# A change to a kernel

A Trainium2 kernel in raw Bass. Each change is traced through the code before it is run; then its result is given, and at the end why.

## The inputs

From the reference program:

~~~python
D_MODEL = 1024
BATCH = 1
SEQ = 256
DEPTH = 2
HEAD_DIM = 64
HEADS_PER_GROUP = 8
DILATION_GROUPS = ((128, 1), (512, 4), (2048, 16))
N_GROUPS = len(DILATION_GROUPS)
N_ATTN_HEADS = N_GROUPS * HEADS_PER_GROUP
QKV_WIDTH = N_ATTN_HEADS * HEAD_DIM
ATTN_OUT = HEADS_PER_GROUP * HEAD_DIM
CONV_WIDTH = D_MODEL
CONV_K = 3
D_FF = ((8 * D_MODEL // 3) + 127) // 128 * 128
IN_WIDTH = 3 * QKV_WIDTH + 3 * CONV_WIDTH + 2 * D_MODEL
NUM_BUCKETS = 32
MAX_DISTANCE = 2048
BLOCK = 128
N_SUB = 3
EPS = 1e-6
NEG_INF = -1e30
DEPTH_2 = 1
CHUNK = 64
N_HEADS = 16
N_KV_HEADS = 4
WINDOW = 128
WINDOW_CHUNKS = WINDOW // CHUNK
N_BUCKETS = 32
MAX_DISTANCE_2 = 128
LRU_WIDTH = D_MODEL
LRU_BLOCKS = 16
LRU_BLOCK = LRU_WIDTH // LRU_BLOCKS
CONV_WIDTH_2 = 4
LRU_C = 8.0
D_FF_2 = 2816
RMS_EPS = 1e-6
Q_W = N_HEADS * HEAD_DIM
KV_W = N_KV_HEADS * HEAD_DIM
IN_W = Q_W + 2 * KV_W + 2 * LRU_WIDTH
N_BRANCHES = 2
NEG_INF_2 = -1e30
_drawn_inputs = setup_inputs
def setup_inputs(seed=0):
    out = dict(first_inputs(seed))
    for name, value in second_inputs(seed + 1).items():
        if name != "x":
            out[name + "_2"] = value
    return out
def setup_inputs(seed=0):
    import zlib
    import numpy as np
    out = dict(_drawn_inputs(seed))
    spreads = {}
    factors = {'rg_a_b_2': 4.374, 'attn_sinks_2': 8.0, 'ffn2_post_g_2': 3.552}
    for name, (base, spread) in spreads.items():
        noise = np.random.default_rng([zlib.crc32(name.encode()), seed]).standard_normal(out[name].shape)
        drawn = base * np.exp(spread * noise) if base else spread * noise
        out[name] = __import__('jax').numpy.asarray(drawn.astype(out[name].dtype))
    for name, factor in factors.items():
        out[name] = (out[name] * factor).astype(out[name].dtype)
    return out
~~~

## The kernel

This version passes the check below. Parts that the changes do not touch are left out, as marked.

~~~python
import itertools
import math
from contextlib import ExitStack
import concourse.bass as bass
from concourse import mybir
F32 = mybir.dt.float32
F32R = mybir.dt.float32r
ALU = mybir.AluOpType
ACT = mybir.ActivationFunctionType
AX = mybir.AxisListType.X
P = 128
T = 256
D = 1024
KC = D // P
FF = 2816
UC = 256
# ... lines 17 to 22 left out
ADA_UNITS = 3 * D // UC
# ... lines 24 to 26 left out
NORMS = len(STAGES)
PAIRS = 8
# ... lines 29 to 34 stand in the diff
V_ADA = 0
V_NORM = 72
# ... lines 37 to 42 left out
V_BA = 344
V_BX = 352
# ... lines 45 to 77 left out
SLOT, PREV, RAW_FULL = slot_tables()
# ... lines 79 to 105 left out
def stat_events():
# ... lines 107 to 116 left out
    return {e: i for i, e in enumerate(ev)}
STAT = stat_events()
# ... lines 119 to 125 stand in the diff
        return "act", sum(by_act(*q) for q in tiles) + j + 1
    return "dve", sum(4 - by_act(*q) for q in tiles) + j - by_act(Aq, t) + 1
# ... lines 128 to 132 left out
def build(nc, a, out):
    ctx = ExitStack()
    with ctx:
        def sb(name, shape, dt=F32, where=None):
            return (where or ctx).enter_context(nc.sbuf_tensor(name, shape, dt))
        def sem(name):
            return ctx.enter_context(nc.semaphore(name))
        scr1 = nc.dram_tensor("bias_lines_1", (COPIES, 41 * 256), F32, kind="Internal").ap()
        scr2 = nc.dram_tensor("bias_lines_2", (16, 384), F32, kind="Internal").ap()
        scr_x = nc.dram_tensor("rows_in_order", (T, D), F32, kind="Internal").ap()
        scr_v = nc.dram_tensor("values_in_order", (T, UC), F32, kind="Internal").ap()
        raw = sb("raw", [P, 4, 2048])
        with ExitStack() as r:
            early = sb("early", [P, 6, 2048], F32, r)
        hi = sb("hi", [P, 3, 2048], F32R)
# ... lines 148 to 150 left out
        nl, nh = nn[:, 0, :, :], nn[:, 1, :, :]
        acc = sb("acc", [P, 3 * D])
        cH = sb("cH", [P, KC, T], F32R)
        cL = sb("cL", [P, KC, T], F32R)
        gate_b = sb("gate_b", [P, D])
        f1 = sb("f1", [P, 512])
        f2 = sb("f2", [P, 512])
        f3 = sb("f3", [P, 512])
        oH1 = sb("oH1", [P, 4, T], F32R)
# ... lines 160 to 166 stand in the diff
        z8 = sb("z8", [P, KC])
        rstd = sb("rstd", [P, len(STAT)])
# ... lines 169 to 178 left out
            S = sb("S", [P, 2, 768], F32, r)
# ... lines 180 to 183 left out
        with ExitStack() as r:
# ... lines 185 to 187 left out
            modt = sb("modt", [P, 16], F32, r)
            nsc = sb("nsc", [P, KC], F32, r)
# ... lines 190 to 220 left out
        with ExitStack() as r:
            xn_a = sb("xn_a", [P, D], F32, r)
# ... lines 223 to 229 stand in the diff
        xc, gl, ra, ig, lt, lw = (acc[:, i * 512:(i + 1) * 512] for i in range(6))
        S2 = S[:, :, 0:2 * 257]
        B2 = B[:, :, 0:2 * 257].rearrange("p r (g n) -> p r g n", g=2)
        def gate_home2(kind, j):
            return f2 if kind == "gc" else f3 if j % 2 else f1
# ... lines 235 to 251 left out
        def parts_of(n):
            c = SLOT[n]
            return (hi[:, c, :], lo[:, c, :]) if c < 3 else (w3[:, 0, :], w3[:, 1, :])
        hs = f3[:, :].rearrange("p (t f) -> p t f", t=2)
        sg = f1[:, :].rearrange("p (t f) -> p t f", t=2)
        PA = ctx.enter_context(nc.psum_tensor("PA", [P, 1024], F32))
        PB = ctx.enter_context(nc.psum_tensor("PB", [P, 1024], F32))
# ... lines 259 to 265 stand in the diff
        PT = PB[:, 0:768]
        PT1 = PB[:, :].rearrange("p (e b q) -> p b e q", e=2, b=8)
# ... lines 268 to 275 stand in the diff
        def pair(i):
            return PB if i % 2 else PA
        def turned(i):
            return pair(i)[:, :].rearrange("p (t x) -> p t x", t=2)[:, :, 0:UC].rearrange("p t (f q) -> p t f q", f=2)
        def by_tile(h):
            return h.rearrange("p f (t q) -> p t f q", t=2)
# ... lines 282 to 288 stand in the diff
        sil_done, h32_done, hT_done = sem("sil_done"), sem("h32_done"), sem("hT_done")
        hH_done, hL_done = sem("hH_done"), sem("hL_done")
        x_in, x_done, sq_done, std_done = sem("x_in"), sem("x_done"), sem("sq_done"), sem("std_done")
        xn_done, tn_done, ua_done, ud_done = sem("xn_done"), sem("tn_done"), sem("ua_done"), sem("ud_done")
        nh_done, nl_done = sem("nh_done"), sem("nl_done")
        rs_done = sem("rs_done")
        gc_done = sem("gc_done")
        mod_done, mods_rdy = sem("mod_done"), sem("mods_rdy")
# ... lines 297 to 311 left out
        const_done, rowsT, vec_done, cs_done = sem("const_done"), sem("rowsT"), sem("vec_done"), sem("cs_done")
# ... lines 313 to 321 left out
        ada_v = a["ada_w"].rearrange("l (k p) f -> l p k f", p=P)
# ... lines 323 to 361 left out
        def in_order(v, Aq, t):
            return v[..., t::2] if Aq == 7 else v[..., t * P:(t + 1) * P]
# ... lines 364 to 369 left out
        @block.sync
        def _(sp):
# ... lines 372 to 385 stand in the diff
                p, u = unit
                n = ada_no(p, u)
                src = ada_v[p // 3][:, :, (p % 3) * 3 * D + u * UC:(p % 3) * 3 * D + (u + 1) * UC]
                if n in TWICE:
                    if n == TWICE[0]:
                        sp.wait_ge(lines_out, LINES_OUT)
                    else:
                        sp.wait_ge(ada_used, TWICE[0] + 1)
# ... lines 394 to 400 stand in the diff
            def ffn(s, g_v, u_v, d_v):
                b = BASE[s]
                mid, end = ffn_ada(s)
                def up(i, kh):
# ... lines 405 to 410 stand in the diff
                up(1, 1)
                load(b + down_unit(0), d_v[0])
                for i in range(NG - 2):
                    up(i + 2, 0)
# ... lines 415 to 429 left out
            def mixer(s, l):
# ... lines 431 to 441 left out
                for n in range(12):
                    c = 3 * QKV + n % 3 * D + n // 3 * UC
                    load(b + 18 + n, win_v[l][:, :, c:c + UC])
                    if n + 12 in MIX_ADA:
                        load_ada(mix_ada(s)[MIX_ADA.index(n + 12) + 1])
# ... lines 447 to 454 stand in the diff
                ffn(3 * l + 2, wg_v[2 * l + 1], wu_v[2 * l + 1], wd_v[2 * l + 1])
            ffn(6, *[v[0] for v in ffn2_v[0]])
            for n, c in enumerate([5, 4, 0, 6, 1, 10, 7, 2, 11, 8, 3, 12, 9]):
                load(BASE[7] + n, win2_v[0][:, :, c * UC:(c + 1) * UC])
            load(BASE[7] + 13, wgate2_v[0][:, :, D:D + UC])
            load(BASE[7] + 14, win2_v[0][:, :, 13 * UC:14 * UC])
# ... lines 461 to 464 left out
            for t in range(2):
                for h in range(2):
                    sp.wait_ge(x_done, x_ready(8, t, h))
                    sp.dma_start(out[t * P:(t + 1) * P, h * 512:(h + 1) * 512], x[:, t, h * 512:(h + 1) * 512])\
                        .then_inc(out_full, 16)
            sp.wait_ge(out_full, 64)
        @block.gpsimd
        def _(gp):
            gp.memset(ident[:, :], 0.0).then_inc(const_done, 1)
            gp.memset(ones[:, :], 1.0).then_inc(const_done, 1)
            gp.memset(eps[:, 0:1], EPS).then_inc(const_done, 1)
            gp.memset(eps[:, 1:2], 4 * EPS).then_inc(const_done, 1)
            gp.memset(z8[:, :], 0.0).then_inc(const_done, 1)
            gp.memset(cpad[:, :, 0:4], 0.0).then_inc(const_done, 1)
            gp.wait_ge(const_done, 6)
            gp.memset(relt1[32:33, :], 1.0).then_inc(const_done, 1)
            gp.wait_ge(const_done, 7)
            gp.affine_select(out=ident[:, :], in_=ident[:, :], compare_op=ALU.not_equal, fill=1.0,
                             base=0, pattern=[[-1, P]], channel_multiplier=1).then_inc(const_done, 1)
            def load_gate(s):
                if s:
                    gp.wait_ge(x_done, x_ready(s - 1, 1, 1))
                if s < 6:
                    l, sub = divmod(s, 3)
                    src = a["ada_b"][l:l + 1, sub * 3 * D + 2 * D:sub * 3 * D + 3 * D]
                else:
                    src = a[("ffn1_post_g_2", "mix_post_g_2", "ffn2_post_g_2")[s - 6]]
                gp.dma_start(gate_b[:, :], src.to_broadcast([P, D])).then_inc(gb_full, 16)
            gp.wait_ge(hi_done, 2)
# ... lines 494 to 499 left out
            gp.dma_start(sinks[:, :], a["attn_sinks_2"].to_broadcast([P, 16])).then_inc(sink_full, 16)
            gp.wait_ge(lines_out, LINES_OUT)
            def load_bias(n, free):
                gp.wait_ge(*free)
                src = bass.AP(scr2.tensor, 2 * n * 384, [[1, P], [384, 2], [1, 256]])
                gp.dma_start(B2[:, n % 2, :, 1:257], src).then_inc(b_full[n % 2], 16)
# ... lines 506 to 556 left out
        def _(act):
            A = nc.scalar.activation
            def split(n):
                act.wait_ge(raw_full[n % 3], RAW_FULL[n])
                if PREV[n] >= 0:
                    act.wait_ge(unit_done, finished(PREV[n]))
                A(parts_of(n)[0], raw_of(n), ACT.Copy).then_inc(hi_done, 1)
            def after(n):
                act.wait_ge(unit_done, finished(n))
            def ones_wide():
                A(ones_w[:, :], ident[:, :], ACT.Identity, scale=0.0, bias=1.0).then_inc(ones_rdy, 1)
            def gate_high(p):
                act.wait_ge(ada_used, ada_no(p, 11) + 1)
                A(gate_hi, acc[:, 2 * D:3 * D], ACT.Copy).then_inc(gate_h, 1)
            sums = itertools.count(1)
            def row_first(e, source, ready, k):
# ... lines 573 to 576 left out
                A(rowsq[:, E, 2:3], rowsq[:, E, 0:1], ACT.Identity, scale=k / D,
                  bias=eps[:, (0 if k == 1.0 else 1):(1 if k == 1.0 else 2)]).then_inc(sq_done, 1)
# ... lines 579 to 594 left out
            def next_stats(s, t):
                norm_x(s + 1, t, lambda h: act.wait_ge(x_done, x_ready(s, t, h, True)))
            def half_of(t):
                return lambda h: x[:, t, h * 512:(h + 1) * 512]
            def norm_x(Aq, t, ready):
                row_std(("n", Aq, t), half_of(t), ready, 1.0)
            def apply(Aq, t, between=None):
                ub = norm_tiles(Aq)[1]
# ... lines 603 to 609 stand in the diff
                    return A(ub[:, c, :], PC[:, t * D + c * P:t * D + (c + 1) * P], ACT.Identity,
                             scale=gain[:, c:c + 1], bias=(z8 if shift is None else shift)[:, c:c + 1])
                def high(j):
                    who, count = evicted(Aq, t, j)
                    act.wait_ge(ua_done if who == "act" else ud_done, count)
                    A(in_order(nh[:, 2 * j:2 * j + 2, :], Aq, t), ub[:, 2 * j:2 * j + 2, :], ACT.Copy)\
                        .then_inc(nh_done, 1)
                evict(0)
                evict(1).then_inc(ua_done, 1)
                evict(2)
                high(0)
                evict(3).then_inc(ua_done, 1)
                if by_act(Aq, t) == 4:
                    act.wait_ge(tn_done, 4 * Aq + 2 * t + 2)
                    evict(4)
                high(1)
                if between is not None:
                    between()
                if by_act(Aq, t) == 4:
                    evict(5).then_inc(ua_done, 1)
                    evict(6)
                high(2)
# ... lines 632 to 637 stand in the diff
                    for t in range(2):
                        next_stats(s, t)
                        if t == 0:
                            act.wait_ge(mod_rowed, Aq)
                            A(acc[:, 0:512], MOD_ROWS, ACT.Copy).then_inc(mod_copied, 1)
# ... lines 643 to 733 left out
            def exps(s):
                act.wait_ge(lg_done, AT2 + s + 1)
                for e in range(2):
                    i = A(logits2(s)[:, e, :], logits2(s)[:, e, :], ACT.Exp,
                          bias=negm[:, s % 4, e:e + 1], accum_out=ssum[:, s % 4, e:e + 1])
                i.then_inc(ex_done, 1)
            def pair_weights_out(l, n):
# ... lines 741 to 743 left out
                A(pT1[:, :].rearrange("p (b e q) -> p b e q", b=8, e=2), PT1, ACT.Copy).then_inc(pt_done, 1)
# ... lines 745 to 750 left out
            def chunk_high(n, c, oH):
                act.wait_ge(av_done, 2 * n + 2)
                A(oH[:, c, :], OB, ACT.Copy).then_inc(oh_done, 1)
            def tail(s, at, units, banks, to_gate, gbias, mH, m32, n0, *per_chunk):
                b = BASE[s] + at
                for n, (kind, j) in enumerate(units):
# ... lines 757 to 764 left out
                    if kind in ("ga", "gc"):
                        dst = to_gate(kind, j)
                        if gbias is None:
                            A(dst[:, :], banks[n], ACT.Tanh, scale=0.5).then_inc(sg_done, 1)
# ... lines 769 to 774 left out
                    elif kind == "yc":
                        act.wait_ge(m32_done, n0 + j + 1)
                        A(mH[:, 2 * j:2 * j + 2, :].rearrange("p c t -> p (c t)"), m32[:, :], ACT.Copy,
                          scale=0.5).then_inc(mH_done, 1)
                    if last:
                        split(b + n + 4)
                    elif kind != "yc":
                        split(b + n + 3)
                A(spare[:, :], eps[:, 0:1], ACT.Sqrt)
            def mixer_behind(s):
                def behind():
                    split(BASE[s] + 2)
# ... lines 787 to 792 stand in the diff
            A(cs[:, :], PA[:, 512:512 + KC], ACT.Silu).then_inc(cs_done, 1)
            act.dma_start(rows[0:72, 0, :], a["ada_b"][0].rearrange("(r f) -> r f", f=P)).then_inc(in_full, 16)
# ... lines 795 to 799 left out
            for n, name in enumerate(("ffn1_pre_g_2", "ffn1_post_g_2", "mix_pre_g_2", "mix_post_g_2",
# ... lines 801 to 803 left out
            act.dma_start(rows[48:80, 2, :], a["conv_w_2"].rearrange("l s (r f) -> (l s r) f", f=P)).then_inc(in_full, 16)
            for n, name in enumerate(("conv_b_2", "rg_a_b_2", "rg_x_b_2", "lru_lambda_2")):
# ... lines 806 to 820 stand in the diff
            A(lamk[:, 1, :], lamk[:, 0, :], ACT.Exp, scale=-1.0).then_inc(lam_a, 1)
            act.wait_ge(lam_a, 2)
# ... lines 823 to 830 stand in the diff
                b = BASE[s]
                for n in range(6):
# ... lines 833 to 839 left out
                for n in range(12):
                    after(b + 6 + n)
                    A((k1 if n % 2 else q1)[:, n // 2 * 2:n // 2 * 2 + 2, :],
                      both[n % 3].rearrange("p (c e t) -> p c e t", c=2, e=2)[:, :, 1, :], ACT.Copy).then_inc(qa_done, 1)
# ... lines 844 to 850 left out
                for j in range(4):
# ... lines 852 to 858 left out
                    A(f1[:, :], prod[0], ACT.Copy).then_inc(cv_act, 1)
                    split(c + 3)
                    after(c + 1)
                    A(f2[:, :], prod[1], ACT.Copy).then_inc(cv_act, 1)
# ... lines 863 to 916 left out
            def recurrent_gates(j):
# ... lines 918 to 920 left out
                for m in range(2):
                    c = 2 * j + m
                    A(ra[:, m * T:(m + 1) * T], RA[:, m * T:(m + 1) * T], ACT.Tanh, scale=0.5,
                      bias=vec[:, V_BA + c:V_BA + c + 1])
                    g = A(ig[:, m * T:(m + 1) * T], RX[:, m * T:(m + 1) * T], ACT.Tanh, scale=0.5,
                          bias=vec[:, V_BX + c:V_BX + c + 1])
# ... lines 927 to 941 left out
            for hu in range(2 * len(SPREAD)):
                c, u = chunk_of(hu), hu // 2 - 1
                j, i = divmod(hu - 2, 6)
                if i == 4 and 0 <= j < 4:
# ... lines 946 to 948 left out
                    A(gl, prod[(1, 0, 1, 0)[j]], ACT.Copy).then_inc(gc_done, 1)
# ... lines 950 to 986 left out
        def _(dve):
            V = nc.vector
            def split(n):
                dve.wait_ge(hi_done, n + 1)
                h, l = parts_of(n)
                V.tensor_tensor(l, raw_of(n), h.bitcast(F32), ALU.subtract).then_inc(lo_done, 1)
# ... lines 993 to 999 stand in the diff
                else:
# ... lines 1001 to 1003 left out
            def gate_low(p):
                dve.wait_ge(gate_h, p + 1)
                V.tensor_tensor(gate_lo, acc[:, 2 * D:3 * D], gate_hi.bitcast(F32), ALU.subtract).then_inc(gate_l, 1)
            def ada_unit(col, w, done):
                o = acc[:, col:col + UC]
                V.tensor_scalar(o, w[:, 0, :], cs[:, 0:1], None, ALU.mult)
                for k in range(1, KC):
                    dve.drain()
                    i = V.scalar_tensor_tensor(o, w[:, k, :], cs[:, k:k + 1], o, ALU.mult, ALU.add)
                i.then_inc(done, 1)
            def ada(unit):
# ... lines 1015 to 1017 left out
                if n in TWICE:
                    dve.wait_ge(ada_full2, (TWICE.index(n) + 1) * 16)
                    ada_unit(unit[1] * UC, ada_b, ada_used)
                else:
                    dve.wait_ge(raw_full[3], ada_full(n) * 16)
# ... lines 1023 to 1041 stand in the diff
                V.tensor_tensor(gate_b[:, 0:512], PB[:, 0:512], gate_b[:, 0:512], ALU.add)
                V.tensor_tensor(gate_b[:, 512:1024], PB[:, 512:1024], gate_b[:, 512:1024], ALU.add)\
                    .then_inc(gate_rdy, 1)
            def recip(e):
# ... lines 1046 to 1050 left out
                dve.drain()
                return rstd[:, E:E + 1]
            def normed(Aq, t):
                xn = norm_tiles(Aq)[0]
                rs = recip(("n", Aq, t))
                if t:
                    dve.wait_ge(tn_done, 4 * Aq + 2)
                elif Aq == 1:
                    dve.wait_ge(lines_out, LINES_OUT)
                for h in range(2):
                    V.tensor_scalar(xn[:, h * 512:(h + 1) * 512], x[:, t, h * 512:(h + 1) * 512], rs, None, ALU.mult)\
                        .then_inc(xn_done, 1)
            def apply(Aq, t):
                ub = norm_tiles(Aq)[1]
                gain, shift = gains(Aq)
                dve.wait_ge(tn_done, 4 * Aq + 2 * t + 2)
                for c in range(4, KC):
                    src = PC[:, t * D + c * P:t * D + (c + 1) * P]
                    if shift is None:
                        i = V.tensor_scalar(ub[:, c, :], src, gain[:, c:c + 1], None, ALU.mult)
                    else:
                        i = V.tensor_scalar(ub[:, c, :], src, gain[:, c:c + 1], shift[:, c:c + 1], ALU.mult, ALU.add)
                    if c % 2:
                        i.then_inc(ud_done, 1)
                        lows(Aq, t, (c // 2 - 2,))
                dve.drain()
                lows(Aq, t, (2, 3))
            def lows(Aq, t, pairs):
                ub = norm_tiles(Aq)[1]
                for j in pairs:
                    dve.wait_ge(nh_done, Aq * 8 + t * 4 + j + 1)
                    V.tensor_tensor(in_order(nl[:, 2 * j:2 * j + 2, :], Aq, t), ub[:, 2 * j:2 * j + 2, :],
                                    in_order(nh[:, 2 * j:2 * j + 2, :], Aq, t).bitcast(F32), ALU.subtract)\
                        .then_inc(nl_done, 1)
            def add_gated(s, t, halves=(0, 1)):
                for h in halves:
                    xh = x[:, t, h * 512:(h + 1) * 512]
                    d_ready(dve, s, t, h)
                    dve.drain()
                    V.tensor_tensor(f1[:, :], PC[:, t * D + h * 512:t * D + (h + 1) * 512],
                                    gate_b[:, h * 512:(h + 1) * 512], ALU.mult)
                    dve.drain()
                    V.scalar_tensor_tensor(xh, f1[:, :], 1.0 if STAGES[s] == "mix1" else 0.5, xh,
                                           ALU.mult, ALU.add).then_inc(x_done, 1)
# ... lines 1095 to 1263 left out
            def pair_logits(l, n):
# ... lines 1265 to 1276 left out
                dve.drain()
                V.reduce_max(negm[:, n % 4, :], S1[:, :].rearrange("p (i k) -> p i k", i=2), AX, negate=True)\
                    .then_inc(lg_done, 1)
            def pair_normalise(l, n):
                dve.wait_ge(ex_done, l * PAIRS + n + 1)
                V.reciprocal(rinv[:, :], ssum[:, n % 4, :])
                dve.drain()
# ... lines 1284 to 1291 left out
            def tail(s, at, units, banks, to_gate, mH, mL, m32, ya, wide, n0, sg0, ada_, *per_chunk):
                sgn = sg0
                b = BASE[s] + at
                for n, (kind, j) in enumerate(units):
# ... lines 1296 to 1310 left out
                    else:
                        dve.wait_ge(sg_done, sgn)
                        V.scalar_tensor_tensor(m32[:, :], to_gate("gc", j)[:, :], 1.0, banks[n], ALU.add, ALU.mult)
                        dve.drain()
# ... lines 1315 to 1319 left out
                        V.scalar_tensor_tensor(mL[:, 2 * j:2 * j + 2, :].rearrange("p c t -> p (c t)"), m32[:, :], 0.5,
                                               mH[:, 2 * j:2 * j + 2, :].rearrange("p c t -> p (c t)").bitcast(F32),
                                               ALU.mult, ALU.subtract).then_inc(mL_done, 1)
                        dve.wait_ge(mL_done, n0 + j + 1)
# ... lines 1324 to 1350 stand in the diff
                V.memset(lines[0:8, 0:5, 0:127], NEG)
                dve.wait_ge(lines_mm, 1)
                V.tensor_copy(lines[0:8, 0, 127:255], PC[0:8, 512 + 128:512 + 384:2])
                V.tensor_copy(lines[0:8, 1:4, 127:255],
                              PC[0:8, 0:1536].rearrange("p (g n) -> p g n", g=3)[:, :, 127:383:2])
                V.tensor_copy(lines[0:8, 4, 127:255], PC[0:8, 512 + 126:512 + 382:2])
                V.tensor_copy(lines[0:16, 5, :], PC[0:16, 1536:1920])
                dve.drain().then_inc(lines_sb, 1)
                dve.wait_ge(lam_a, 4)
                V.tensor_scalar(lamk[:, 4, :], lamk[:, 1, :], 1.0, None, ALU.add)
                dve.drain()
                V.tensor_scalar(lamk[:, 5, :], lamk[:, 4, :], -1.0, None, ALU.add)
                dve.drain()
                V.tensor_tensor(lamk[:, 5, :], lamk[:, 1, :], lamk[:, 5, :], ALU.subtract)
                V.reciprocal(lamk[:, 0, :], lamk[:, 4, :])
                dve.drain()
                V.tensor_tensor(lamk[:, 5, :], lamk[:, 5, :], lamk[:, 0, :], ALU.mult)
                V.tensor_tensor(lamk[:, 2, :], lamk[:, 2, :], lamk[:, 3, :], ALU.add)
                dve.drain()
                V.tensor_tensor(lamk[:, 2, :], lamk[:, 2, :], lamk[:, 5, :], ALU.add)
                dve.drain()
# ... lines 1372 to 1374 left out
                dve.drain()
            def mixer(s, l):
                b = BASE[s]
                V.tensor_copy(cwl[:, :], vec[:, l * 24 + V_CONV:l * 24 + V_CONV + 24])
                for n in range(18):
                    if n == 12:
                        gates_in(s)
                    if n >= 6:
                        dve.wait_ge(qa_done, l * 12 + n - 5)
                        o = (k1 if n % 2 else q1)[:, (n - 6) // 2 * 2:(n - 6) // 2 * 2 + 2, :]
                        V.tensor_tensor(o, both[n % 3].rearrange("p (c e t) -> p c e t", c=2, e=2)[:, :, 0, :], o,
                                        ALU.add).then_inc(qk_done, 1)
# ... lines 1387 to 1393 left out
                def conv(j, taps):
                    for tap in taps:
                        if tap:
                            dve.drain()
# ... lines 1398 to 1447 left out
            def ffn_change(s, late, behind):
                def early():
# ... lines 1450 to 1514 left out
            def taps2(j, taps):
                for tap in taps:
                    dve.drain()
# ... lines 1518 to 1523 left out
            for hu in range(2 * len(SPREAD)):
# ... lines 1525 to 1537 left out
                if i == 4 and 1 <= j < 4:
                    lru(j - 1, 3)
                    dve.drain()
# ... lines 1541 to 1556 left out
        def _(pe):
            MM = nc.tensor.matmul
            def arrive(n):
                pe.wait_ge(lo_done, n + 1)
            def mm3(o, n, c0, w, xh, xl, first, last):
                wh, wl = parts_of(n)
                MM(o, wh[:, c0:c0 + w], xl, start=first, stop=False, skip_group_check=True)
                MM(o, wl[:, c0:c0 + w], xh, start=False, stop=False, skip_group_check=True)
                return MM(o, wh[:, c0:c0 + w], xh, start=False, stop=last, skip_group_check=True)
            def tok3(o, n, c0, w, xh, xl, first, last):
                wh, wl = parts_of(n)
                MM(o, xl, wh[:, c0:c0 + w], start=first, stop=False, skip_group_check=True)
# ... lines 1569 to 1575 stand in the diff
                for kk in range(nk):
                    i = mm3(o[:, m * T:(m + 1) * T], n, kk * cw + m * P, P, xh[:, kk, :], xl[:, kk, :],
                            kk == 0, kk == nk - 1)
                return i
            def unit(n, o, xh, xl, nk=KC, cw=UC):
# ... lines 1581 to 1584 left out
            def unit_both(n, o):
                arrive(n)
                wh, wl = parts_of(n)
                for m in range(2):
                    for kk in range(KC):
# ... lines 1590 to 1592 left out
                        i = MM(o[:, m * 512:m * 512 + T], wl[:, c], nh[:, kk, :], start=False, stop=kk == KC - 1,
                               skip_group_check=True)
# ... lines 1595 to 1613 left out
            def mod_rows(p):
                pe.wait_ge(ada_used, ada_no(p, 7) + 1)
# ... lines 1616 to 1620 left out
            def mod_turn(p):
# ... lines 1622 to 1624 left out
                i.then_inc(mod_done, 1)
# ... lines 1626 to 1633 left out
            def turn_x(Aq, t):
                bare = Aq - 1 in BARE
                src = x[:, t, :] if bare else norm_tiles(Aq)[0]
                for h in range(2):
                    if bare:
                        pe.wait_ge(x_done, x_ready(Aq - 1, t, h, True))
                    else:
                        pe.wait_ge(xn_done, 4 * Aq + 2 * t + h + 1 - (4 if Aq > 6 else 0))
                    for c in range(4 * h, 4 * h + 4):
                        i = nc.tensor.transpose(PC[:, t * D + c * P:t * D + (c + 1) * P], src[:, c * P:(c + 1) * P],
                                                ident[:, :])
                    i.then_inc(tn_done, 1)
            def ffn(s, fo, first=None):
# ... lines 1647 to 1652 stand in the diff
                    elif kh:
                        m.then_inc(gu0_done, 1)
# ... lines 1655 to 1659 left out
                def down(i, t, h):
# ... lines 1661 to 1663 left out
                    for f in range(2):
                        m = tok3(PC[:, t * D + h * 512:t * D + (h + 1) * 512], n, f * D + h * 512, 512,
                                 tile_of(hid(cH, i), f, t), tile_of(hid(cL, i), f, t), i == 0 and f == 0, i == NG - 1 and f == 1)
                    if (t, h) == (1, 1):
# ... lines 1668 to 1677 stand in the diff
                    if i == 7 and s < 6:
                        pe.wait_ge(gate_rdy, s + 1)
                    up(i, 0, 0)
                    up(i, 0, 1)
# ... lines 1682 to 1783 left out
            def tail(s, at, units, banks, oH, oL, wide_, first_units, nka, taken, first_yc=None):
                for n, (kind, j) in enumerate(units):
# ... lines 1786 to 1790 left out
                    elif kind == "ya" and wide_:
                        arrive(k)
                        for m in range(4):
                            for kk in range(nka):
                                if m == 0 and kk in (0, nka - 1):
                                    pe.wait_ge(ol_done, taken - (1 if kk == 0 else 0))
# ... lines 1797 to 1806 left out
            def out_proj(s, mH, mL, n0):
                b = BASE[s] + UNITS[STAGES[s]] - 4
                def part(j, t):
                    arrive(b + j)
                    pe.wait_ge(mL_done, n0 + j + 1)
                    for h in range(2):
                        for kk in range(2):
                            m = tok3(PC[:, t * D + h * 512:t * D + (h + 1) * 512], b + j, kk * D + h * 512, 512,
                                     tile_of(mH, 2 * j + kk, t), tile_of(mL, 2 * j + kk, t),
                                     j == 0 and kk == 0, j == 3 and kk == 1)
                        if j == 3 and (t, h) != (1, 1):
                            m.then_inc(d_done, 1)
                    if t:
                        m.then_inc(unit_done, 1)
# ... lines 1821 to 1832 left out
            pe.wait_ge(const_done, 8)
            pe.wait_ge(c_full, 16)
            MM(PA[:, 512:512 + KC], crow[:, :], ident[0:KC, 0:KC], start=True, stop=True).then_inc(c_turned, 1)
            pe.wait_ge(cs_done, 1)
            def rows_turned():
                pe.wait_ge(in_full, 18 * 16)
# ... lines 1839 to 1866 stand in the diff
                    MM(PC[0:8, n * 512:n * 512 + 384], relt1[:, g * 8:(g + 1) * 8], oneh1[:, g * 384:(g + 1) * 384],
                       start=True, stop=True)
                MM(PC[0:16, 1536:1920], relt2[:, :], oneh2[:, :], start=True, stop=True).then_inc(lines_mm, 1)
            def mixer(s, l):
# ... lines 1871 to 1893 left out
                for j in range(4):
                    c = b + 18 + 3 * j
                    for u in range(3):
# ... lines 1897 to 1912 left out
                        half(c + u, prod[u], 1, nh, nl).then_inc(unit_done, 1)
                def last_turn(k, o):
# ... lines 1915 to 1918 left out
                    half(k, o, 1, nh, nl).then_inc(unit_done, 1)
# ... lines 1920 to 2043 left out
~~~

## The check

Each version is built for the chip and then run in the instruction-level simulator with its race detector on. The run must end, and the outputs must be finite and agree with the reference within bounds. A version can fail by a data race, a semaphore race, a deadlock, NaN or inf, wrong values, a read of memory that it has not written, or a refusal by the build. The simulator fills memory that was never written with NaN and refuses most reads of bytes that still belong to an earlier tile. The race detector takes semaphore waits and drains, with what follows from them, as order. Queue order serves between TensorE's matmuls and transposes, except in the row-tile case below; on another engine it does not order a compute instruction's write after an earlier compute instruction's read, whatever the distance. It also counts as data races, when nothing orders them, two engines on one PSUM bank and 32-partition quadrant, reads included; two matmuls from different row tiles of one tiling mode into one bank and quadrant; and two Pool instructions in which different Q7 cores both read or both write the same 16 partitions, the cores being counted from each operand's start partition. A wait on an engine's compute instruction covers its earlier compute instructions. Most reads of SBUF or PSUM bytes last written under another tensor's name are refused, padding included.

## Change 1, to the kernel above

~~~diff
--- before.py
+++ after.py
@@ -29,6 +29,7 @@
 COPIES = 16
 LINES_OUT = 16 * (COPIES + 1)
 AT2 = 2 * PAIRS
+FIRST_ADA = (0, 1, 4, 5, 2, 3, 6, 7)
 SPREAD = ("c", "q", "g", "c", "q", "g", "c", "q", "g", "c", "ga", "g", "gc", "ga")
 CONV_AT = (2, 8, 14, 20)
 TAIL_AT1, TAIL_AT2 = 30, 14
@@ -119,7 +120,11 @@
 def squared(s, t, h):
     return 3 * STAT[("p", s, t)] + (3 if h else 1)
 def by_act(Aq, t):
+    if Aq == 0:
+        return 4 - 4 * t
     return 4 if t == 0 and Aq <= 7 else 2
+def ready_no(Aq, t, j):
+    return Aq * 8 + (t * 4 + j if Aq else j // 2 * 4 + t * 2 + j % 2) + 1
 def evicted(Aq, t, j):
     tiles = [(q, u) for q in range(Aq) for u in range(2)] + [(Aq, u) for u in range(t)]
     if j < by_act(Aq, t):
@@ -160,7 +165,7 @@
         oL1 = sb("oL1", [P, 4, T], F32R)
         ident = sb("ident", [P, P])
         small = sb("small", [P, 8])
-        ones, spare, eps, rinv = small[:, 0:1], small[:, 1:2], small[:, 2:4], small[:, 4:6]
+        ones, spare, eps, rinv, halves2 = small[:, 0:1], small[:, 1:2], small[:, 2:4], small[:, 4:6], small[:, 6:8]
         vec = sb("vec", [P, 384])
         cs = sb("cs", [P, KC])
         cwl = sb("cwl", [P, 24])
@@ -223,7 +228,7 @@
             ub_a = sb("ub_a", [P, KC, P], F32, r)
             ada_b = sb("ada_second", [P, 2 * D], F32, r)
             final_b = sb("final_b", [P, D], F32, r)
-            sb("pad_b", [P, D], F32, r)
+            ub_first = sb("ub_first", [P, KC, P], F32, r)
             xn_b = sb("xn_b", [P, D], F32, r)
             ub_b = sb("ub_b", [P, KC, P], F32, r)
         ada_b = ada_b[:, :].rearrange("p (k f) -> p k f", k=KC)
@@ -259,7 +264,9 @@
         PC = ctx.enter_context(nc.psum_tensor("PC", [P, 2048], F32))
         prod = [PA[:, 0:512], PA[:, 512:1024], PC[:, 1536:2048]]
         both = [PA[:, :], PC[:, 0:1024], PC[:, 1024:2048]]
-        MOD = PB[:, 512:528]
+        MOD = PB[:, 256:272]
+        ADA_ROWS = [PB[:, 0:P], PB[:, 512:512 + P]]
+        cs_wide = f1[:, 0:KC * 32].rearrange("p (k m) -> p k m", k=KC)
         MOD_ROWS = PB[:, 512:1024]
         MOD_COLS = PB[:, 0:512]
         SC = PC[:, 0:1024]
@@ -268,8 +275,8 @@
         OB = PC[:, 1024:1280]
         RA = PB[:, 512:1024]
         RX = PC[:, 1536:2048]
-        def first_ada(u):
-            home = raw[:, u, :] if u < 4 else early[:, (1, 2, 4, 5)[u - 4], :]
+        def first_ada(n):
+            home = raw[:, n, :] if n < 4 else early[:, (1, 2, 4, 5)[n - 4], :]
             return home.rearrange("p (k f) -> p k f", k=KC)
         gate_hi = oH1[:, :, :].rearrange("p c t -> p (c t)")
         gate_lo = oL1[:, :, :].rearrange("p c t -> p (c t)")
@@ -282,7 +289,8 @@
         raw_full = [sem(f"raw_full{i}") for i in range(4)]
         ada_full2 = sem("ada_full2")
         ada_in = [sem(f"ada_in{i}") for i in range(4)]
-        ada_d, ada_p, ada_used = sem("ada_d"), sem("ada_p"), sem("ada_used")
+        ada_p, ada_cp, ada_used = sem("ada_p"), sem("ada_cp"), sem("ada_used")
+        wide_rdy, raw_half, first_high = sem("wide_rdy"), sem("raw_half"), sem("first_high")
         first_low = sem("first_low")
         hi_done, lo_done, unit_done = sem("hi_done"), sem("lo_done"), sem("unit_done")
         gu0_done, d_done = sem("gu0_done"), sem("d_done")
@@ -372,14 +380,22 @@
             def load(n, *srcs):
                 if n >= 3:
                     sp.wait_ge(lo_done, n - 2)
-                elif n == 1:
-                    sp.wait_ge(ada_p, 1)
                 else:
-                    sp.wait_ge(ada_d, n // 2 + 1)
+                    sp.wait_ge(ada_p, n + 1)
                 dst = raw[:, n % 3, :].rearrange("p (k f) -> p k f", k=srcs[0].shape[1])
                 w = srcs[0].shape[2]
+                if n == 1:
+                    for g, src in enumerate(srcs):
+                        sp.dma_start(dst[:, 0:2, g * w:(g + 1) * w], src[:, 0:2, :]).then_inc(raw_half, 16)
+                    for g, src in enumerate(srcs):
+                        sp.dma_start(dst[:, 2:4, g * w:(g + 1) * w], src[:, 2:4, :]).then_inc(raw_full[1], 16)
+                    return
                 for g, src in enumerate(srcs):
                     sp.dma_start(dst[:, :, g * w:(g + 1) * w], src).then_inc(raw_full[n % 3], 16)
+            def first_load(n):
+                u = FIRST_ADA[n]
+                sp.dma_start(first_ada(n), ada_v[0][:, :, u * UC:(u + 1) * UC])\
+                    .then_inc(raw_full[n] if n < 4 else ada_in[n - 4], 16)
             def load_ada(unit):
                 if unit is None:
                     return
@@ -394,7 +410,7 @@
                     sp.dma_start(ada_b, src).then_inc(ada_full2, 16)
                     return
                 if n == 0:
-                    sp.wait_ge(ada_p, 2)
+                    sp.wait_ge(ada_p, 4)
                 else:
                     sp.wait_ge(ada_used, n - 1 if n - 1 in TWICE else n)
                 sp.dma_start(raw[:, 3, :].rearrange("p (k f) -> p k f", k=KC), src).then_inc(raw_full[3], 16)
@@ -405,6 +421,9 @@
                     rows_, c = slice(4 * kh, 4 * kh + 4), slice(i * UC, (i + 1) * UC)
                     load(b + up_unit(i, kh), g_v[:, rows_, c], u_v[:, rows_, c])
                 up(0, 0)
+                if s == 0:
+                    for n in range(4, 8):
+                        first_load(n)
                 up(0, 1)
                 load_ada(mid[1])
                 up(1, 0)
@@ -447,8 +466,8 @@
                 tail(s, TAIL_AT1, TAIL1,
                      {"ga": (win_v[l], 3 * QKV + 4 * D, UC), "ya": (wao_v[l], 0, 512),
                       "gc": (win_v[l], 3 * QKV + 3 * D, UC), "yc": (wco_v[l], 0, UC)}, wo_v[l], s + 1)
-            for u in range(8):
-                sp.dma_start(first_ada(u), ada_v[0][:, :, u * UC:(u + 1) * UC])                    .then_inc(raw_full[u] if u < 4 else ada_in[u - 4], 16)
+            for n in range(4):
+                first_load(n)
             for l in range(DEPTH):
                 ffn(3 * l, wg_v[2 * l], wu_v[2 * l], wd_v[2 * l])
                 mixer(3 * l + 1, l)
@@ -603,7 +622,7 @@
                 gain, shift = gains(Aq)
                 act.wait_ge(tn_done, 4 * Aq + 2 * t + 1)
                 if Aq < 6 and t == 0:
-                    act.wait_ge(mods_rdy, Aq + 1)
+                    act.wait_ge(mods_rdy, Aq + 2)
                 if t:
                     act.wait_ge(nl_done, Aq * 8 + 4)
                 def evict(c):
@@ -632,6 +651,15 @@
                 if by_act(Aq, t) == 4:
                     evict(7).then_inc(ua_done, 1)
                 high(3)
+            def first_evict(c):
+                i = A(ub_b[:, c, :], PC[:, c * P:(c + 1) * P], ACT.Identity, scale=nsc[:, c:c + 1], bias=modt[:, c:c + 1])
+                if c % 2:
+                    i.then_inc(ua_done, 1)
+            def first_highs(t, pairs):
+                for j in pairs:
+                    act.wait_ge(ud_done if t else ua_done, j + 1)
+                    A(in_order(nh[:, 2 * j:2 * j + 2, :], 0, t), (ub_first if t else ub_b)[:, 2 * j:2 * j + 2, :], ACT.Copy)\
+                        .then_inc(nh_done, 1)
             def change(s, between, behind):
                 Aq = s + 1
                 if s < 5:
@@ -787,6 +815,7 @@
                     A(spare[:, :], eps[:, 0:1], ACT.Silu)
                 return behind
             act.dma_start(crow[:, :], a["c"].rearrange("l (r f) -> (l r) f", f=P)).then_inc(c_full, 16)
+            act.dma_start(x[:, :, :], a["x"].rearrange("b (p e) d -> (b p) e d", e=2)).then_inc(x_in, 16)
             act.wait_ge(const_done, 6)
             A(spare[:, :], eps[:, 0:1], ACT.Silu)
             act.wait_ge(c_turned, 1)
@@ -806,15 +835,14 @@
                 act.dma_start(rows[80 + 8 * n:88 + 8 * n, 2, :], a[name].rearrange("l (r f) -> (l r) f", f=P))\
                     .then_inc(in_full, 16)
             act.dma_start(rows[112:128, 2, :], a["b_gate_2"].rearrange("l (r f) -> (l r) f", f=P)).then_inc(in_full, 16)
+            act.wait_ge(const_done, 8)
+            ones_wide()
+            for t in range(2):
+                norm_x(0, t, lambda h: act.wait_ge(x_in, 16))
             act.dma_start(oneh1[:, :], a["onehot_1"]).then_inc(rel_full, 16)
             act.dma_start(oneh2[:, :], a["onehot_2"]).then_inc(rel_full, 16)
             act.dma_start(relt1[0:32, :], a["rel_bias"]).then_inc(rel_full, 16)
             act.dma_start(relt2[:, :], a["rel_bias_2"]).then_inc(rel_full, 16)
-            act.dma_start(x[:, :, :], a["x"].rearrange("b (p e) d -> (b p) e d", e=2)).then_inc(x_in, 16)
-            act.wait_ge(const_done, 8)
-            ones_wide()
-            for t in range(2):
-                norm_x(0, t, lambda h: act.wait_ge(x_in, 16))
             act.wait_ge(vec_done, 1)
             A(lamk[:, 0, :], vec[:, V_LAM:V_LAM + KC], ACT.Abs).then_inc(lam_a, 1)
             act.wait_ge(lam_a, 1)
@@ -823,8 +851,28 @@
             A(lamk[:, 2, :], lamk[:, 1, :], ACT.Ln, bias=1.0).then_inc(lam_a, 1)
             A(lamk[:, 3, :], vec[:, V_LAM:V_LAM + KC], ACT.Relu, scale=-1.0).then_inc(lam_a, 1)
             split(0)
-            apply(0, 0, lambda: split(1))
-            apply(0, 1)
+            act.wait_ge(tn_done, 1)
+            act.wait_ge(mods_rdy, 1)
+            first_evict(0)
+            first_evict(1)
+            first_highs(0, (0,))
+            first_evict(2)
+            first_evict(3)
+            first_highs(0, (1,))
+            first_highs(1, (0, 1))
+            act.wait_ge(tn_done, 2)
+            act.wait_ge(mods_rdy, 2)
+            first_evict(4)
+            first_evict(5)
+            first_highs(0, (2,))
+            act.wait_ge(raw_half, 32)
+            A(hi[:, SLOT[1], 0:1024], raw[:, 1, 0:1024], ACT.Copy).then_inc(first_high, 1)
+            first_evict(6)
+            first_evict(7)
+            first_highs(0, (3,))
+            act.wait_ge(raw_full[1], RAW_FULL[1])
+            A(hi[:, SLOT[1], 1024:2048], raw[:, 1, 1024:2048], ACT.Copy).then_inc(hi_done, 1)
+            first_highs(1, (2, 3))
             A(spare[:, :], eps[:, 0:1], ACT.Silu)
             split(2)
             def mixer(s, l):
@@ -993,7 +1041,10 @@
             def low_part(n, half):
                 h, l = parts_of(n)
                 c = slice(half * 1024, (half + 1) * 1024)
-                dve.wait_ge(hi_done, n + 1)
+                if n == 1 and half == 0:
+                    dve.wait_ge(first_high, 1)
+                else:
+                    dve.wait_ge(hi_done, n + 1)
                 i = V.tensor_tensor(l[:, c], raw[:, n % 3, c], h[:, c].bitcast(F32), ALU.subtract)
                 if half:
                     i.then_inc(lo_done, 1)
@@ -1023,19 +1074,38 @@
                     ada_unit(unit[1] * UC, raw[:, 3, :].rearrange("p (k f) -> p k f", k=KC), ada_used)
             def mods(p):
                 l, s = divmod(p, 3)
-                dve.wait_ge(mod_done, p + 1)
+                dve.wait_ge(mod_done, p + 2)
                 bias = vec[:, l * 128 + s * 24:l * 128 + s * 24 + 16]
-                if p == 0:
-                    V.tensor_tensor(modt[:, :], MOD, bias, ALU.add)
-                else:
-                    V.tensor_tensor(modt[:, :].rearrange("p (q c) -> p q c", q=4),
-                                    MOD_COLS.rearrange("p (c q z) -> p q c z", c=4, q=4)[:, :, :, 0],
-                                    bias.rearrange("p (q c) -> p q c", q=4), ALU.add)
+                V.tensor_tensor(modt[:, :].rearrange("p (q c) -> p q c", q=4),
+                                MOD_COLS.rearrange("p (c q z) -> p q c z", c=4, q=4)[:, :, :, 0],
+                                bias.rearrange("p (q c) -> p q c", q=4), ALU.add)
                 dve.drain()
                 g = V_NORM + l * 24 + s * 8
                 V.scalar_tensor_tensor(nsc[:, :], modt[:, 8:16], 1.0, vec[:, g:g + KC], ALU.add, ALU.mult)\
                     .then_inc(mods_rdy, 1)
                 dve.drain()
+            def first_mods(h):
+                def part(v):
+                    return v.rearrange("p (q c) -> p q c", q=2)[:, :, 4 * h:4 * h + 4]
+                dve.wait_ge(mod_done, h + 1)
+                V.tensor_tensor(part(modt[:, :]), part(MOD), part(vec[:, 0:16]), ALU.add)
+                dve.drain()
+                g = V_NORM + 4 * h
+                V.scalar_tensor_tensor(nsc[:, 4 * h:4 * h + 4], modt[:, 8 + 4 * h:12 + 4 * h], 1.0, vec[:, g:g + 4],
+                                       ALU.add, ALU.mult).then_inc(mods_rdy, 1)
+                dve.drain()
+            def first_evict(c):
+                i = V.tensor_scalar(ub_first[:, c, :], PC[:, D + c * P:D + (c + 1) * P], nsc[:, c:c + 1], modt[:, c:c + 1],
+                                    ALU.mult, ALU.add)
+                if c % 2:
+                    i.then_inc(ud_done, 1)
+            def first_lows(t, j):
+                dve.wait_ge(nh_done, ready_no(0, t, j))
+                V.tensor_tensor(in_order(nl[:, 2 * j:2 * j + 2, :], 0, t), (ub_first if t else ub_b)[:, 2 * j:2 * j + 2, :],
+                                in_order(nh[:, 2 * j:2 * j + 2, :], 0, t).bitcast(F32), ALU.subtract).then_inc(nl_done, 1)
+            def ada_copy(n):
+                dve.wait_ge(ada_p, n + 1)
+                V.tensor_copy(acc[:, n * P:(n + 1) * P], ADA_ROWS[n % 2]).then_inc(ada_cp, 1)
             def gates_in(p):
                 dve.wait_ge(gate_mm, p + 1)
                 dve.wait_ge(gb_full, (p + 1) * 16)
@@ -1324,27 +1394,44 @@
                     if kind != "yc":
                         split(b + n + 3)
                 split(b + len(units) + 3)
+            dve.wait_ge(const_done, 8)
+            V.tensor_tensor(halves2, ident[:, 0:33:32], ident[:, 64:97:32], ALU.add)
             dve.wait_ge(cs_done, 1)
-            for n, u in enumerate((0, 2, 4, 5, 7)):
-                if n == 2:
-                    dve.wait_ge(rowsT, 1)
-                    V.tensor_copy(vec[:, :], PA[:, 0:384]).then_inc(vec_done, 1)
-                if n == 3:
-                    normed(0, 0)
-                dve.wait_ge(raw_full[u] if u < 4 else ada_in[u - 4], 16)
-                ada_unit(u * UC, first_ada(u), ada_d)
+            V.tensor_copy(cs_wide, cs[:, :].unsqueeze(2).to_broadcast([P, KC, 32])).then_inc(wide_rdy, 1)
+            ada_copy(0)
+            ada_copy(1)
+            normed(0, 0)
             normed(0, 1)
-            mods(0)
+            dve.wait_ge(rowsT, 1)
+            V.tensor_copy(vec[:, :], PA[:, 0:384]).then_inc(vec_done, 1)
+            ada_copy(2)
+            ada_copy(3)
+            first_mods(0)
+            dve.wait_ge(tn_done, 3)
+            for c in range(4):
+                first_evict(c)
             low_part(0, 0)
-            lows(0, 0, (0,))
+            first_lows(0, 0)
             low_part(0, 1)
-            lows(0, 0, (1,))
+            first_lows(0, 1)
+            dve.drain()
+            first_lows(1, 0)
+            first_lows(1, 1)
+            for n in range(4, 8):
+                ada_copy(n)
+            first_mods(1)
+            dve.wait_ge(tn_done, 4)
+            first_evict(4)
+            first_evict(5)
+            first_lows(0, 2)
             low_part(1, 0)
-            lows(0, 0, (2,))
+            first_evict(6)
+            first_evict(7)
+            first_lows(0, 3)
             low_part(1, 1)
-            lows(0, 0, (3,))
             dve.drain()
-            apply(0, 1)
+            first_lows(1, 2)
+            first_lows(1, 3)
             split(2)
             def small_terms():
                 V.memset(cpad[:, :, 132:133], 0.0)
@@ -1569,7 +1656,7 @@
                 MM(o, xh, wl[:, c0:c0 + w], start=False, stop=False, skip_group_check=True)
                 return MM(o, xh, wh[:, c0:c0 + w], start=False, stop=last, skip_group_check=True)
             def need(Aq, t, k):
-                pe.wait_ge(nl_done, Aq * 8 + t * 4 + k // 2 + 1)
+                pe.wait_ge(nl_done, ready_no(Aq, t, k // 2))
             def tile_of(v, k, t):
                 return v[:, k, t * P:(t + 1) * P]
             def half(n, o, m, xh, xl, nk=KC, cw=UC):
@@ -1647,6 +1734,8 @@
                 b = BASE[s]
                 def up(i, kh, t, Aq=None, mid=None):
                     n = b + up_unit(i, kh)
+                    if n == 0 and t == 0:
+                        pe.wait_ge(vec_done, 1)
                     m = wide(n, pair(i)[:, t * 512:(t + 1) * 512], kh, t, kh == 0, kh == 1, Aq, mid)
                     if t:
                         m.then_inc(unit_done, 1)
@@ -1668,10 +1757,23 @@
                         m.then_inc(unit_done, 1)
                     elif i == NG - 1:
                         m.then_inc(d_done, 1)
-                up(0, 0, 0, s)
-                up(0, 1, 0, s, (lambda: turn_x(s, 1)) if s else None)
-                up(0, 0, 1, s)
-                up(0, 1, 1, s)
+                if s:
+                    up(0, 0, 0, s)
+                    up(0, 1, 0, s, lambda: turn_x(s, 1))
+                    up(0, 0, 1, s)
+                    up(0, 1, 1, s)
+                else:
+                    up(0, 0, 0, s)
+                    ada_rows(4)
+                    up(0, 0, 1, s)
+                    ada_rows(5)
+                    ada_rows(6)
+                    for n in range(4, 7):
+                        ada_turn(n)
+                    ada_rows(7)
+                    ada_turn(7)
+                    up(0, 1, 0, s)
+                    up(0, 1, 1, s)
                 if first is not None:
                     first()
                 for i in range(1, NG):
@@ -1839,28 +1941,36 @@
                 for r in range(3):
                     i = nc.tensor.transpose(PA[:, r * P:(r + 1) * P], rows[:, r, :], ident[:, :])
                 i.then_inc(rowsT, 1)
-            def ada_cols_of(u):
-                w = first_ada(u)
-                pe.wait_ge(raw_full[u] if u < 4 else ada_in[u - 4], 16)
-                for f in range(2):
-                    for k in range(KC):
-                        i = MM(MOD[:, 2 * u + f:2 * u + f + 1], w[:, k, f * P:(f + 1) * P], cs[:, k:k + 1],
-                               start=k == 0, stop=k == KC - 1, skip_group_check=True)
+            def ada_rows(n):
+                w = first_ada(n)
+                pe.wait_ge(raw_full[n] if n < 4 else ada_in[n - 4], 16)
+                if n >= 2:
+                    pe.wait_ge(ada_cp, n - 1)
+                if n == 4:
+                    pe.wait_ge(mods_rdy, 1)
+                for k in range(4):
+                    for q in range(4):
+                        f, kk = q % 2, q // 2 * 4 + k
+                        i = MM(ADA_ROWS[n % 2][32 * q:32 * q + 32, :], cs_wide[:, kk, :],
+                               w[:, kk, f * P:(f + 1) * P], start=k == 0, stop=k == 3, skip_group_check=True)
                 i.then_inc(ada_p, 1)
-            for n, u in enumerate((0, 2, 4, 5, 7)):
-                if n == 0:
-                    ada_cols_of(1)
-                    rows_turned()
-                if n == 1:
-                    ada_cols_of(3)
-                if n == 3:
-                    turn_x(0, 0)
-                    ada_cols_of(6)
-                pe.wait_ge(ada_d, n + 1)
-                for c in (2 * u, 2 * u + 1):
-                    i = MM(MOD[:, c:c + 1], acc[:, c * P:(c + 1) * P], ones[:, 0:1], start=True, stop=True)
-            i.then_inc(mod_done, 1)
+            def ada_turn(n):
+                pe.wait_ge(ada_cp, n // 4 * 4 + 3 if n % 4 < 3 else n + 1)
+                u = FIRST_ADA[n]
+                i = MM(MOD[:, 2 * u:2 * u + 2], acc[:, n * P:(n + 1) * P], halves2, start=True, stop=True, skip_group_check=True)
+                if n % 4 == 3:
+                    i.then_inc(mod_done, 1)
+            pe.wait_ge(wide_rdy, 1)
+            ada_rows(0)
+            ada_rows(1)
+            turn_x(0, 0)
             turn_x(0, 1)
+            rows_turned()
+            ada_rows(2)
+            for n in range(3):
+                ada_turn(n)
+            ada_rows(3)
+            ada_turn(3)
             def bias_lines():
                 pe.wait_ge(rel_full, 4 * 16)
                 for n, g in enumerate((1, 0, 2)):
~~~

### Trace

1. Hunks in diff order.
- `FIRST_ADA` is added.
- `by_act(0,t)` becomes 4 and 0. `ready_no` is added.
- `halves2` is `small[:, 6:8]`, and `pad_b` becomes `ub_first`.
- `MOD` moves to PB 256:272 (first PB bank). `ADA_ROWS` are PB 0:128 (first bank) and 512:640 (second bank). `cs_wide` is f1 0:256.
- `first_ada` is indexed by n. Semaphores `ada_cp`, `wide_rdy`, `raw_half` and `first_high` arrive, and `ada_d` goes.
- SP: load(1) is split in two, four first loads follow load(0), and the `ada_p` counts change.
- ACT: `mods_rdy` is waited at Aq+2, `first_evict`/`first_highs` are added, and the x DMA and norms move up.
- DVE: half of `low_part(1)` waits `first_high`; `mods`, `first_mods`, `first_evict`, `first_lows`, `ada_copy` and the opening order change.
- PE: `need`, the vec wait, the up order for s=0, `ada_rows` and `ada_turn` change.

2. Arithmetic of `ada_rows`. `f, kk = q % 2, q // 2 * 4 + k`: q=0 sums f0 over k 0..3, q=1 sums f1 over 0..3, q=2 sums f0 over 4..7, q=3 sums f1 over 4..7. Rows 32q..32q+31 hold copies of the same sum. `halves2` has ones at rows 0 and 64 in column 0, and at rows 32 and 96 in column 1. So `acc.T @ halves2` gives f0 and f1, in MOD columns 2u and 2u+1. For n 0..3, u is 0,1,4,5, giving columns 0..3 and 8..11, exactly `part(MOD)` at h=0. For n 4..7, u is 2,3,6,7, giving 4..7 and 12..15. The values agree.

3. Do four interleaved groups in one bank clear each other? Each starts at k==0 in its own quadrant, and the PSUM page of the Trainium skill states that groups in different quadrants of one bank are independent. K is 128 in all of them, so there is one row tile. Output starts 0, 32, 64 and 96 are legal column tiles. Shapes are lhsT [128,32], rhs [128,128], out [32,128].

4. Bank conflicts in PB. rows(2) waits `ada_cp`>=1, so copy 0 has left the first bank. turn(0..2) write MOD in that bank and wait `ada_cp`>=3, so copy 2 has left it. rows(3) waits 2 and uses the other bank. turn(3) waits 4. `first_mods(0)` reads MOD after `mod_done` 1, and rows(4) reuses that bank only after `pe.wait_ge(mods_rdy, 1)`. Second half: rows(5) waits 4, rows(6) waits 5, turn(4..6) wait 7, rows(7) waits 6 in the second bank, turn(7) waits 8. `first_mods(1)` waits `mod_done` 2. Later `up(1,...)` writes PB behind `nl_done` 5 or more, signalled after `first_mods(1)` on DVE. No overlap is left.

5. A start in the first bank clears bits, not data, so MOD columns survive the later turns. After rows(4) and rows(6) only the new columns are read.

6. Bank PA 0:512: `rows_turned` writes it, DVE copies it to `vec`, and up(0,0,0) waits `vec_done`. PA 512:1024 held `c`, read before `cs_done`, which PE awaited. PC: ACT evicts t=0 banks after `tn_done` 1 and 2, DVE evicts t=1 banks after 3 and 4; each h half is one bank.

7. Counts of high and low. ACT order is (0,0),(0,1),(1,0),(1,1),(0,2),(0,3),(1,2),(1,3) as (t,j). `ready_no(0,t,j)` gives 1,2,3,4,5,6,7,8 in that order, and the DVE lows follow it. `ua_done` reaches 4 and `ud_done` 4; `evicted` for Aq=1 starts from 4+0 and 0+4, matching. For Aq>0 `ready_no` is the old formula.

8. Extra `mod_done` and `mods_rdy`: two from p=0, so p=1 waits 3, and ACT for Aq=1 waits `Aq + 2` = 3. Consistent in the printed lines.

9. Raw slots. load(0), load(1), load(2) wait `ada_p` 1, 2, 3, each after the matmuls that read that slot. load_ada n==0 waits 4 for slot 3. load(1) puts 2x16 on `raw_half` and 2x16 on `raw_full[1]`, so `RAW_FULL[1]` keeps its 16+32 total. `dst[:, 0:2]` is 2x512 = columns 0:1024, the half converted after `raw_half` 32.

10. Is `hi` slot 1 or a `lo` slot overwritten while `early` is still read? By the declaration order early slot 1 shares bytes with hi slot 1. The ACT write follows `mods_rdy` 2, hence `mod_done` 2, hence rows(4..7). `low_part(1,0)` sits after `first_mods(1)`. Ordered. The `lo` declaration is left out.

11. Deadlock walk. PE: rows 0, rows 1, turn_x(0,0), turn_x(0,1), rows_turned, rows 2, turns 0..2, rows 3, turn 3. DVE: copies 0 and 1, normed both, vec, copies 2 and 3, first_mods(0). normed(0,1) waits `tn_done` 2, given by turn_x(0,0). ACT runs its norms before waiting `vec_done`. Next, up(0,0,0) needs nl 1 and 2, up(0,0,1) needs 3 and 4, and DVE emits all four before copy 4. ACT reaches `first_highs(1, (0,1))` with `ud_done` 2 already due from DVE. Copies 4..7 need `ada_p` 5..8, and turn(4) needs copy 6, whose rows(6) comes before it. SP issues n 4..7 before the load(1) wait. No cycle.

12. Same-engine order on DVE. `vec` read in `first_mods(0)`: the chain copy(3), `ada_cp` 4, turn(3), `mod_done` 1 covers it. `modt` to `nsc` has a drain. `first_evict` follows a drain. `first_lows(1, ...)` read `ub_first` after a drain and through `ud_done`/`nh_done`. `halves2` reaches PE through `ada_cp` 3. It is written after `const_done` 8, and `small` columns 6:8 have no other printed name.

13. `cs_wide` lives in f1 until rows(7). Could a norm on ACT write f1 meanwhile? The scratch of `row_first` is left out. `add_gated` on DVE writes f1 beside `next_stats` on ACT, which speaks against f1 being that scratch. The silu use of f1 follows PE work issued after rows(7).

14. `ub_first` takes the bytes of `pad_b`, 4 KiB, sizes unchanged. Do early tenants (`rows`, `oneh1`, `lines`) share them? Their declarations are left out. `lines_out` waits guard `ada_b` and the Aq=1 tile, showing that tenants reach at least that far. Whether they reach the pad cannot be settled here.

15. Reordered up(0,...): bank-0 group kh0, then kh1, with no start in that bank between. `unit_done` order is still unit 0, then unit 1.

16. Weighing: every printed count closes. The riskiest new access is the write of MOD in the bank DVE drains, closed by the `ada_cp` wait in `ada_turn` and by `mods_rdy` 1 in rows(4). The remaining doubt is the placement of `ub_first`, where a fault would be a data race. The forecast is a pass.

Verdict before the run: it passes the check (chance of passing: 77 in 100).

### Result

The version passed the check. It also gave the right result on a Trainium2 chip.

## Why change 1 passed

A near version failed with a data race:

~~~text
PsumBankConflict: PSUM bank conflict (core 0): DVE READ(PB) and the earlier PE WRITE(PB) both use PSUM bank 2, partitions 0-31, and nothing orders them: the earlier instruction is PE instruction #26 and engine DVE is only synchronized with PE instructions through #17.
Prior Instruction I-7375 :  PE Matmult out=[dt.float32@PB_set+128:[[1024, 32], [1, 128]]] in=[dt.float32@raw_set+2560:[[8192, 128], [1, 128]], dt.float32@f1_set+64:[[512, 128], [1, 32]]] start_tensor_calc=False stop_tensor_calc=False tile_size=(128, 32) tile_position=(0, 0) 
[cut]
~~~

From that version to this one:

~~~diff
--- before.py
+++ after.py
@@ -265,6 +265,6 @@
         prod = [PA[:, 0:512], PA[:, 512:1024], PC[:, 1536:2048]]
         both = [PA[:, :], PC[:, 0:1024], PC[:, 1024:2048]]
-        MOD = PB[:, 512:528]
-        ADA_ROWS = PB[:, 0:512]
+        MOD = PB[:, 256:272]
+        ADA_ROWS = [PB[:, 0:P], PB[:, 512:512 + P]]
         cs_wide = f1[:, 0:KC * 32].rearrange("p (k m) -> p k m", k=KC)
         MOD_ROWS = PB[:, 512:1024]
@@ -1106,5 +1106,5 @@
             def ada_copy(n):
                 dve.wait_ge(ada_p, n + 1)
-                V.tensor_copy(acc[:, n * P:(n + 1) * P], ADA_ROWS[:, n % 4 * P:(n % 4 + 1) * P]).then_inc(ada_cp, 1)
+                V.tensor_copy(acc[:, n * P:(n + 1) * P], ADA_ROWS[n % 2]).then_inc(ada_cp, 1)
             def gates_in(p):
                 dve.wait_ge(gate_mm, p + 1)
@@ -1767,7 +1767,9 @@
                     ada_rows(4)
                     up(0, 0, 1, s)
-                    for n in range(5, 8):
-                        ada_rows(n)
-                        ada_turn(n - 1)
+                    ada_rows(5)
+                    ada_rows(6)
+                    for n in range(4, 7):
+                        ada_turn(n)
+                    ada_rows(7)
                     ada_turn(7)
                     up(0, 1, 0, s)
@@ -1943,14 +1945,16 @@
                 w = first_ada(n)
                 pe.wait_ge(raw_full[n] if n < 4 else ada_in[n - 4], 16)
-                if n >= 4:
-                    pe.wait_ge(ada_cp, n - 3)
+                if n >= 2:
+                    pe.wait_ge(ada_cp, n - 1)
+                if n == 4:
+                    pe.wait_ge(mods_rdy, 1)
                 for k in range(4):
                     for q in range(4):
                         f, kk = q % 2, q // 2 * 4 + k
-                        i = MM(ADA_ROWS[32 * q:32 * q + 32, n % 4 * P:(n % 4 + 1) * P], cs_wide[:, kk, :],
+                        i = MM(ADA_ROWS[n % 2][32 * q:32 * q + 32, :], cs_wide[:, kk, :],
                                w[:, kk, f * P:(f + 1) * P], start=k == 0, stop=k == 3, skip_group_check=True)
                 i.then_inc(ada_p, 1)
             def ada_turn(n):
-                pe.wait_ge(ada_cp, n + 1)
+                pe.wait_ge(ada_cp, n // 4 * 4 + 3 if n % 4 < 3 else n + 1)
                 u = FIRST_ADA[n]
                 i = MM(MOD[:, 2 * u:2 * u + 2], acc[:, n * P:(n + 1) * P], halves2, start=True, stop=True, skip_group_check=True)
@@ -1960,12 +1964,11 @@
             ada_rows(0)
             ada_rows(1)
-            ada_turn(0)
             turn_x(0, 0)
-            ada_turn(1)
             turn_x(0, 1)
             rows_turned()
             ada_rows(2)
+            for n in range(3):
+                ada_turn(n)
             ada_rows(3)
-            ada_turn(2)
             ada_turn(3)
             def bias_lines():
~~~

The easiest break was a bank conflict between DVE copying one unit's rows out of PB and PE already computing the next unit. `ADA_ROWS = [PB[:, 0:P], PB[:, 512:512 + P]]` puts neighbouring units in different banks. `pe.wait_ge(ada_cp, n - 1)` admits unit n only after the copy of unit n-2. `ada_turn` writes `MOD` in the first bank, so turns 0 to 2 wait for `ada_cp` 3 and turns 4 to 6 for 7. `pe.wait_ge(mods_rdy, 1)` keeps unit 4 behind the DVE read of `MOD`.

The near version kept all rows in `PB[:, 0:512]`, one bank. Its message names a PE write at PB+128 with inputs raw+2560 and f1+64: unit 1, q=0, kk=2. One earlier matmul for `c` and 16 of unit 0 make 17, and the ninth of unit 1 is #26, as the message says. The DVE read is likely `ada_copy(0)`, whose wait `ada_p` 1 covers PE only through #17. Disjoint columns do not help: the PSUM page states that two engines on one bank and quadrant collide, reads included, and the message applies that rule.

The trace in hindsight. The forecast was right. Step 4 decided it, with the counts 1, 2, 4, 5, 6 for the rows and 3, 4, 7, 8 for the turns, all of which recount correctly.

Step 4 never names the pair that failed nearby, unit 1's write beside the copy of unit 0; "uses the other bank", said of rows(3), and "in the second bank", said of rows(7), carry the reason. Step 16 ranks `MOD` as the riskiest access and leaves out the alternation of banks.

Step 10 leaned on unprinted `lo` and `SLOT` contents, step 13 on a guess about `row_first`'s scratch, and step 14 on unprinted early tenants. The pass settles those three doubts for this version in the simulator, and the correct chip output shows no harm there.

To carry over. When a PE-to-DVE handoff through PSUM is pipelined, map each write and each copy to bank and quadrant, and require either another bank or quadrant, or a wait that covers the copy before the next write. Disjoint columns of one bank do not separate the engines.
